# A change to a kernel

A Trainium2 kernel in raw Bass. Each change is traced through the code before it is run; then its result is given, and at the end why.

## The inputs

From the reference program:

~~~python
D_MODEL = 1024
BATCH = 1
SEQ = 512
DEPTH = 2
N_MIXERS = 3
D_FF = 2816
LN_EPS = 1e-5
ALPHA = (2 * DEPTH) ** 0.25
BETA = (8 * DEPTH) ** -0.25
GRID_W = 64
NA_HEADS = 16
NA_HEAD_DIM = D_MODEL // NA_HEADS
NA_ROWS = 8
NA_COLS = 16
NA_QB = 16
HGRN_HEAD_DIM = 128
HGRN_HEADS = D_MODEL // HGRN_HEAD_DIM
HGRN_CHUNK = 64
S5_GROUP_CH = 16
S5_STATE = 64
S5_GROUPS = D_MODEL // S5_GROUP_CH
S5_GROUP_BLOCK = 16
N_NA_LAYERS = (DEPTH + N_MIXERS - 1) // N_MIXERS
N_HGRN_LAYERS = (DEPTH + N_MIXERS - 2) // N_MIXERS
N_S5_LAYERS = (DEPTH + N_MIXERS - 3) // N_MIXERS
kernel_name = 'hybrid_na_hgrn2_s5_macaron_deepnorm_encoder'
_drawn_inputs = setup_inputs
def setup_inputs(seed: int = 0) -> dict:
    key = jax.random.key(seed)
    ks = jax.random.split(key, 24)
    d = D_MODEL
    def nrm(k, shape, s):
        return jax.random.normal(k, shape, jnp.float32) * s
    s5_shape = (N_S5_LAYERS, 2, S5_GROUPS, S5_STATE)
    n_idx = jnp.arange(S5_STATE, dtype=jnp.float32)
    return {
        'x': nrm(ks[0], (BATCH, SEQ, d), 1.0),
        'c': nrm(ks[1], (BATCH, d), 1.0),
        'ada_w': nrm(ks[2], (DEPTH, d, 9 * d), d ** -0.5),
        'ada_b': nrm(ks[3], (DEPTH, 9 * d), 0.01),
        'ln_g': 1.0 + nrm(ks[4], (DEPTH, 3, d), 0.01),
        'ln_b': nrm(ks[5], (DEPTH, 3, d), 0.01),
        'ffn_w_in': nrm(ks[6], (DEPTH, 2, d, 2 * D_FF), d ** -0.5),
        'ffn_w_out': nrm(ks[7], (DEPTH, 2, D_FF, d), BETA * D_FF ** -0.5),
        'na_w_qkv': nrm(ks[8], (N_NA_LAYERS, d, 3 * d), d ** -0.5),
        'na_rpb': nrm(ks[9], (N_NA_LAYERS, NA_HEADS, 2 * NA_ROWS - 1, 2 * NA_COLS - 1), 0.1),
        'na_w_out': nrm(ks[10], (N_NA_LAYERS, d, d), BETA * d ** -0.5),
        'hgrn_w_in': nrm(ks[11], (N_HGRN_LAYERS, d, 5 * d), d ** -0.5),
        'hgrn_lb_logits': nrm(ks[12], (2, DEPTH, d), 0.1),
        'hgrn_norm_g': 1.0 + nrm(ks[13], (N_HGRN_LAYERS, d), 0.01),
        'hgrn_w_out': nrm(ks[14], (N_HGRN_LAYERS, d, d), BETA * d ** -0.5),
        's5_a_re': -0.5 + nrm(ks[15], s5_shape, 0.01),
        's5_a_im': math.pi * n_idx + nrm(ks[16], s5_shape, 0.01),
        's5_log_dt': jax.random.uniform(ks[17], (N_S5_LAYERS, 2, S5_GROUPS), jnp.float32, math.log(1e-3), math.log(1e-1)),
        's5_b_re': nrm(ks[18], (N_S5_LAYERS, S5_GROUPS, S5_STATE, S5_GROUP_CH), (2 * S5_GROUP_CH) ** -0.5),
        's5_b_im': nrm(ks[19], (N_S5_LAYERS, S5_GROUPS, S5_STATE, S5_GROUP_CH), (2 * S5_GROUP_CH) ** -0.5),
        's5_c_re': nrm(ks[20], (N_S5_LAYERS, S5_GROUPS, S5_GROUP_CH, S5_STATE), S5_STATE ** -0.5),
        's5_c_im': nrm(ks[21], (N_S5_LAYERS, S5_GROUPS, S5_GROUP_CH, S5_STATE), S5_STATE ** -0.5),
        's5_d': nrm(ks[22], (N_S5_LAYERS, d), 1.0),
        's5_w_out': nrm(ks[23], (N_S5_LAYERS, d, 2 * d), BETA * d ** -0.5),
    }
def setup_inputs(seed=0):
    import zlib
    import numpy as np
    out = dict(_drawn_inputs(seed))
    spreads = {}
    factors = {'ada_b': 7.337, 'na_rpb': 8.0, 'hgrn_lb_logits': 8.0, 'hgrn_norm_g': 8.0}
    for name, (base, spread) in spreads.items():
        noise = np.random.default_rng([zlib.crc32(name.encode()), seed]).standard_normal(out[name].shape)
        drawn = base * np.exp(spread * noise) if base else spread * noise
        out[name] = jnp.asarray(drawn.astype(out[name].dtype))
    for name, factor in factors.items():
        out[name] = (out[name] * factor).astype(out[name].dtype)
    return out
~~~

## The kernel

This version passes the check below. Parts that the changes do not touch are left out, as marked.

~~~python
from contextlib import ExitStack
import concourse.bass as bass
from concourse import mybir
class Phase:
    def __init__(self, kind, iters, body, kt, ffn=None, layer=None, sub=None, half=None, tile0=0, mixer=None, last=False,
                 per_tile=1, ln=None):
        self.kind, self.iters, self.body, self.kt = kind, iters, body, kt
        self.ffn, self.layer, self.sub, self.half, self.tile0 = ffn, layer, sub, half, tile0
# ... lines 9 to 16 stand in the diff
F32 = mybir.dt.float32
F32R = mybir.dt.float32r
BF16 = mybir.dt.bfloat16
U8 = mybir.dt.uint8
NEG = -3.0e38
T = 512
D = 1024
KT = D // P
F = 2816
FT = F // P
LAYERS = 2
MODS = 9
EPS = 1e-5
ALPHA = (2 * LAYERS) ** 0.25
# ... lines 31 to 33 left out
HD = D // NA_HEADS
# ... lines 35 to 41 left out
RPB_R, RPB_C = 15, 31
TAB_C = 64
HEADS = 8
CH = 64
# ... lines 46 to 51 stand in the diff
        self.w_lo_done = sem("w_lo_done")
        self.unit_done = sem("unit_done")
        self.pair_free = sem("pair_free")
        self.silu_done = sem("silu_done")
# ... lines 56 to 71 left out
        self.norm_done = sem("norm_done")
# ... lines 73 to 81 left out
        self.cols = sem("cols")
        self.x_loaded = sem("x_loaded")
        self.xt_mm = sem("xt_mm")
        self.xt_done = sem("xt_done")
        self.ada_step = sem("ada_step")
        self.acc_out_ready = sem("acc_out_ready")
        self.ada_reduced = sem("ada_reduced")
        self.fin_done = sem("fin_done")
        self.fin_mm = sem("fin_mm")
        self.fin_left = sem("fin_left")
        self.fin_right = sem("fin_right")
        self.out_done = sem("out_done")
        self.tab_zero = sem("tab_zero")
# ... lines 95 to 146 left out
        self.n2_done = sem("n2_done")
        self.hhi_done = sem("hhi_done")
        self.ho_ready = sem("ho_ready")
        self.hconst = sem("hconst")
# ... lines 151 to 157 stand in the diff
    def add(**k):
        phases.append(Phase(**k))
    for ffn in range(4):
        layer, sub = ffn // 2, ffn % 2
        for half, pairs in enumerate(HALF_PAIRS):
            add(kind="in", ffn=ffn, layer=layer, sub=sub, half=half, iters=pairs // 2, body=4, kt=KT, tile0=half * HALF_PAIRS[0])
            add(kind="out", ffn=ffn, layer=layer, sub=sub, half=half, iters=KT // 2, body=4, kt=pairs // 2, tile0=half * HALF_PAIRS[0],
                last=half == 1, per_tile=2, ln=[0, 2, 3, 5][ffn])
        if ffn == 0:
            add(kind="na", iters=NA_HEADS // 2, body=3, kt=KT)
            add(kind="out", ffn=None, mixer="na", iters=KT // 4, body=4, kt=KT, last=True, per_tile=1, ln=1)
# ... lines 169 to 177 stand in the diff
        ph.n = n
        ph.u0, ph.p0, ph.y0, ph.t0 = unit, pair, otile, stat
        ph.uses, ph.last_user = list(uses), list(last_user)
        for s in range(ph.body):
            uses[s] += ph.iters
            last_user[s] = unit + (ph.iters - 1) * ph.body + s
        unit += ph.iters * ph.body
        if ph.kind == "in":
            pair += 2 * ph.iters
        if ph.kind == "out":
# ... lines 188 to 190 left out
    phases[-1].units = unit
    return phases
def build(nc, x_in, c_in, ada_w, ada_b, ln_g, ln_b, ffn_w_in, ffn_w_out, na_w_qkv, na_rpb, na_w_out,
          hgrn_w_in, hgrn_lb_logits, hgrn_norm_g, hgrn_w_out, out):
    phases = plan_phases()
    ctx = ExitStack()
    with ctx:
        def sb(name, shape, dt=F32, where=ctx):
            return where.enter_context(nc.sbuf_tensor(name, shape, dt))
# ... lines 200 to 216 left out
        one = sb("one", [P, 1])
        eps_col = sb("eps_col", [P, 1])
        vec = sb("vec", [P, 3, P])
        c_silu = sb("c_silu", [P, KT])
        mods = sb("mods", [P, LAYERS, MODS, KT])
        A = sb("A", [P, NLN, KT])
        B = sb("B", [P, NLN, KT])
# ... lines 224 to 229 left out
        reg = ExitStack()
        with reg:
            x_tok = sb("x_tok", [P, T // P, D], where=reg)
            boot = [sb(f"boot{i}", [P, D], where=reg) for i in range(7)]
            vrow = sb("vrow", [P, 3, P], where=reg)
        reg = ExitStack()
        with reg:
            g_hi = sb("g_hi", [P, HALF_PAIRS[0], T], F32R, where=reg)
# ... lines 238 to 244 stand in the diff
        with reg:
            ona_hi = sb("ona_hi", [P, KT, T], F32R, where=reg)
            ona_lo = sb("ona_lo", [P, KT, T], F32R, where=reg)
            q_sb = sb("q_sb", [P, GRID, ROWS], where=reg)
# ... lines 249 to 261 left out
        reg = ExitStack()
# ... lines 263 to 288 left out
        ps = ctx.enter_context(nc.psum_tensor("ps", [P, 8, 512], F32))
        S = Semaphores(lambda name: ctx.enter_context(nc.semaphore(name)))
# ... lines 291 to 297 left out
        ada = ada_w.rearrange("l (k p) n -> l k p n", p=P)
        def unit_of(ph, i, s):
            return ph.u0 + ph.body * i + s
        def source(ph, i, s):
            if ph.kind == "in":
                col = (ph.tile0 + s // 2) * P + (F if s % 2 else 0)
                return win[ph.layer, ph.sub, :, :, bass.ds(i * (2 * P) + col, P)]
            if ph.kind == "na":
                return wqkv[0, :, :, bass.ds(i * P + s * D, P)]
            if ph.kind == "hg":
                return whg[0, :, :, bass.ds(i * P + s * D, P)]
            if ph.ffn is None:
                w = wna if ph.mixer == "na" else whgo
                return w[0, :, :, bass.ds(i * (4 * P) + s * P, P)]
            k0 = ph.tile0 + (s % 2) * ph.kt
            return wout[ph.layer, ph.sub, :, k0:k0 + ph.kt, bass.ds(i * (2 * P) + (s // 2) * P, P)]
        def slot_free(eng, sem, ph, i, s):
            if isinstance(i, int) and i == 0:
                if ph.last_user[s] is not None:
# ... lines 317 to 319 left out
        def lot(ph, i, s):
            return i * 16 + 16 * (ph.uses[s] + 1)
        def drive(eng, convert, finish, end, after, ride=None):
            for n, ph in enumerate(phases):
                with eng.Fori(1, ph.iters) as i:
                    for s in range(ph.body):
                        convert(ph, i, s)
                        finish(ph, i - 1, s)
                        if ride is not None and ph.ada is not None:
                            ride(ph, i, s)
                    end(ph, i - 1)
                nxt = phases[n + 1] if n + 1 < len(phases) else None
                for s in range(max(ph.body, 4)):
                    if nxt is not None and s < min(nxt.body, 4):
# ... lines 334 to 340 stand in the diff
                if nxt is not None and nxt.body == 5:
                    convert(nxt, 0, 4)
        def ph_h(ph):
            return [0, 2, 3, 5][ph.ffn]
        def g_base(ph):
            return phases[ph.n - 1].p0
        @block.sync
        def _(sp):
            def load(ph, i, s):
                slot_free(sp, S.w_lo_done, ph, i, s)
# ... lines 351 to 361 stand in the diff
                        sp.wait_ge(S.bias_done, i * 2 + hp - 1)
                    sp.dma_start(tab[hp][:].rearrange("p a b -> p (a b)"),
                                 bass.AP(tensor=table, offset=i * (2 * (RPB_R + 1) * TAB_C) + hp * (RPB_R + 1) * TAB_C,
                                         ap=[[1, QB], [TAB_C, ROWS], [1, ROWS * TAB_C]])).then_inc(S.tab_loaded[hp], 16)
            sp.dma_start(vrow[0:72, 0, :], ada_b[0].rearrange("(r p) -> r p", p=P)).then_inc(S.small_in, 16)
            sp.dma_start(vrow[0:72, 1, :], ada_b[1].rearrange("(r p) -> r p", p=P)).then_inc(S.small_in, 16)
            sp.dma_start(vrow[72:120, 0, :], ln_g.rearrange("l s (r p) -> (l s r) p", p=P)).then_inc(S.small_in, 16)
            sp.dma_start(vrow[72:120, 1, :], ln_b.rearrange("l s (r p) -> (l s r) p", p=P)).then_inc(S.small_in, 16)
# ... lines 370 to 383 stand in the diff
            sp.dma_start(table[:, 0:RPB_R, 16:16 + RPB_C], na_rpb[0]).then_inc(S.tab_in, 16)
            sp.wait_ge(S.tab_in, 16)
            for n, ph in enumerate(phases):
                if ph.kind == "na":
                    sp.wait_ge(S.unit_done, ph.u0)
                    tab_loads(0)
                with sp.Fori(1, ph.iters) as i:
# ... lines 391 to 406 stand in the diff
                sp.wait_ge(S.fin_left, t + 1)
                sp.wait_ge(S.fin_right, t + 1)
                sp.dma_start(out[0, t * P:(t + 1) * P, :], x_tok[:, t, :]).then_inc(S.out_done, 16)
            sp.wait_ge(S.out_done, 16 * (T // P))
        @block.scalar
        def _(act):
            def convert(ph, i, s):
                act.wait_ge(S.w_loaded[s], lot(ph, i, s))
                slot_free(act, S.unit_done, ph, i, s)
                nc.scalar.activation(w_hi[s][:, 0:ph.kt, :], raw[s][:, 0:ph.kt, :], ACT.Copy).then_inc(S.w_hi_done, 1)
            def finish(ph, i, s):
                if ph.kind == "in" and s % 2 == 1:
# ... lines 419 to 422 left out
                if ph.kind == "out" and ph.last and s % ph.per_tile == ph.per_tile - 1:
# ... lines 424 to 428 left out
                if ph.kind == "na":
# ... lines 430 to 434 left out
                    if s == 2:
                        if not (isinstance(i, int) and i == 0):
# ... lines 437 to 442 left out
                if ph.kind == "hg":
                    act.wait_ge(S.unit_done, unit_of(ph, i, s) + 1)
                    bank = ps[:, [0, 1, 2, 0, 1][s], :]
                    if s == 0:
                        if not (isinstance(i, int) and i == 0):
# ... lines 448 to 457 left out
            def wait_heads(i):
                if not (isinstance(i, int) and i == 0):
                    act.wait_ge(S.s_mm, i * 2)
            def end(ph, i):
                if ph.kind == "na":
                    act.wait_ge(S.vkey_mm, i + 1)
                    if not (isinstance(i, int) and i == 0):
# ... lines 465 to 499 left out
            def make_h(n):
                for k in range(KT):
                    act.wait_ge(S.norm_done, n * KT + k + 1)
# ... lines 503 to 505 left out
                    nc.scalar.activation(h_hi[:, k, :], x[:, k, :], ACT.Identity, bias=B[:, n, k:k + 1],
                                         scale=A[:, n, k:k + 1]).then_inc(S.h_hi_done, 1)
            def after(ph):
# ... lines 509 to 517 left out
                else:
                    for k in range(KT):
                        act.wait_ge(S.norm_done, (n + 1) * KT + k + 1)
                        nc.scalar.activation(x[:, k, :], x[:, k, :], ACT.Identity, bias=AB[:, n, k:k + 1],
                                             scale=AG[:, n, k:k + 1]).then_inc(S.fin_done, 1)
                    for t in range(T // P):
                        act.wait_ge(S.fin_mm, 2 * t + 1)
                        nc.scalar.activation(x_tok[:, t, 0:D // 2], ps[:, 2 * t, :], ACT.Copy).then_inc(S.fin_left, 1)
            act.wait_ge(S.vec_done, 1)
            nc.scalar.activation(c_silu[:], ps[:, 6, 2 * P + 40:2 * P + 48], ACT.Silu).then_inc(S.silu_c, 1)
            for k in range(KT):
                act.wait_ge(S.xt_mm, k + 1)
                nc.scalar.activation(x[:, k, :], ps[:, k % 6, :], ACT.Copy, scale=ALPHA).then_inc(S.xt_done, 1)
# ... lines 531 to 538 left out
        def _(dve):
            count = {"cols": 0}
            def col(ins):
                count["cols"] += 1
                ins.then_inc(S.cols, 1)
                dve.wait_ge(S.cols, count["cols"])
            def convert(ph, i, s):
                dve.wait_ge(S.w_hi_done, unit_of(ph, i, s) + 1)
                nc.vector.tensor_tensor(w_lo[s][:, 0:ph.kt, :], raw[s][:, 0:ph.kt, :], w_hi[s][:, 0:ph.kt, :].bitcast(F32),
                                        ALU.subtract).then_inc(S.w_lo_done, 1)
            def finish(ph, i, s):
                if ph.kind == "in" and s % 2 == 1:
# ... lines 551 to 553 left out
                    nc.vector.tensor_tensor(g32[par][:], s_tmp[par][:], ps[:, s, :], ALU.mult).then_inc(S.pair_free, 1)
                    dve.wait_ge(S.pair_free, pair + 3)
                    nc.vector.tensor_scalar(g_hi[:, bass.ds(i * 2 + par, 1)], g32[par][:], 1.0, None, ALU.mult).then_inc(S.g_hi_done, 1)
                    dve.wait_ge(S.g_hi_done, pair + 1)
                    nc.vector.tensor_tensor(g_lo[:, bass.ds(i * 2 + par, 1)], g32[par][:],
                                            g_hi[:, bass.ds(i * 2 + par, 1)].bitcast(F32), ALU.subtract).then_inc(S.g_ready, 1)
                if ph.kind == "out" and s % ph.per_tile == ph.per_tile - 1:
# ... lines 561 to 565 left out
                    if not ph.last:
                        if ph.ln > 0:
                            dve.wait_ge(S.x_ready, KT * ph.ln)
                        nc.vector.scalar_tensor_tensor(out=xo, in0=ps[:, 4 + j % 2, :], scalar=m[:, bass.ds(tile, 1)], in1=xo,
                                                       op0=ALU.mult, op1=ALU.add).then_inc(S.y_read, 1)
                    else:
# ... lines 572 to 576 left out
                        nc.vector.scalar_tensor_tensor(out=zt[j % 2][:], in0=ps[:, 4 + j % 2, :], scalar=m[:, bass.ds(tile, 1)],
                                                       in1=xo, op0=ALU.mult, op1=ALU.add).then_inc(S.y_read, 1)
                        dve.wait_ge(S.y_read, tile + ph.y0 + 3)
                        nc.vector.tensor_scalar(xo, zt[j % 2][:], 1.0, None, ALU.mult).then_inc(S.x_copied, 1)
# ... lines 581 to 585 left out
            def end(ph, i):
                if ph.kind == "na":
                    for hp in range(2):
# ... lines 589 to 600 left out
                        nc.vector.tensor_scalar(p_neg[hp][:], p_max[hp][:], -1.0, None, ALU.mult).then_inc(S.neg_done, 1)
# ... lines 602 to 617 left out
                    nc.vector.tensor_scalar(ona_hi[:, bass.ds(i, 1)], zt[0][:], 1.0, None, ALU.mult).then_inc(S.o_hi_done, 1)
# ... lines 619 to 623 left out
            def hgrn_end(ph, i):
                chunked = [lambda a: a.rearrange("p (c t) -> p c t", t=CH)] * 2
                for d in range(2):
                    n = i * 2 + d
                    dve.wait_ge(S.ev_done, i * 5 + 3 + d)
                    nc.vector.tensor_scalar(f_sig[d][:], f_sig[d][:], lb1[:, d, bass.ds(i, 1)], lb[:, d, bass.ds(i, 1)],
                                            ALU.mult, ALU.add).then_inc(S.f_done, 1)
                    dve.wait_ge(S.f_done, n + 1)
                    nc.vector.tensor_scalar(kk[d][:], f_sig[d][:], -1.0, 1.0, ALU.mult, ALU.add).then_inc(S.k1_done, 1)
                for d in range(2):
# ... lines 634 to 637 left out
                    if not (isinstance(i, int) and i == 0):
                        dve.wait_ge(S.inter_mm, i * 2)
                    nc.vector.tensor_tensor_scan(out=cum[d][:, ::step], data0=keep[d][:, ::step], data1=lg[d][:, ::step],
                                                 initial=0.0, op0=ALU.mult, op1=ALU.add).then_inc(S.cum_done, 1)
# ... lines 642 to 649 left out
                    nxt = b[:, lo:lo + NCH - 1, ref:ref + 1].rearrange("p a b -> p (a b)")
# ... lines 651 to 655 left out
                    nc.vector.tensor_tensor(g, g, nxt, ALU.add).then_inc(S.gs2_done, 1)
                for d in range(2):
# ... lines 658 to 660 left out
                    nc.vector.tensor_tensor(e1[d][:], q_raw[:], e1[d][:], ALU.mult).then_inc(S.qq_done, 1)
                    dve.wait_ge(S.k1_done, n + 1)
                    dve.wait_ge(S.e2_done, n + 1)
                    nc.vector.tensor_tensor(kk[d][:], kk[d][:], lg[d][:], ALU.mult).then_inc(S.kk_done, 1)
                for d in range(2):
# ... lines 666 to 668 left out
                    if not (isinstance(i, int) and i == 0):
# ... lines 670 to 673 left out
                for d in range(2):
# ... lines 675 to 678 left out
                    for m, ch in enumerate(order[:-1]):
# ... lines 680 to 682 left out
                        else:
                            dve.wait_ge(S.st_done, n * (NCH - 1) + m)
                            nc.vector.scalar_tensor_tensor(out=st[d][:, m], in0=st[d][:, m - 1], scalar=gam[d][:, ch:ch + 1],
                                                           in1=new, op0=ALU.mult, op1=ALU.add).then_inc(S.st_done, 1)
                dve.wait_ge(S.hrstd_done, i + 1)
                nc.vector.tensor_tensor(q_raw[:], ps[:, 7, :], q_sig[:], ALU.mult).then_inc(S.n1_done, 1)
                dve.wait_ge(S.n1_done, i + 1)
                dve.wait_ge(S.gs_done, i + 1)
                nc.vector.scalar_tensor_tensor(out=gt_raw[:], in0=q_raw[:], scalar=vec[:, 2, bass.ds(i, 1)], in1=gt_raw[:],
                                               op0=ALU.mult, op1=ALU.mult).then_inc(S.n2_done, 1)
                dve.wait_ge(S.n2_done, i + 1)
                nc.vector.tensor_scalar(ohg_hi[:, bass.ds(i, 1)], gt_raw[:], 1.0, None, ALU.mult).then_inc(S.hhi_done, 1)
# ... lines 695 to 725 stand in the diff
                sc = mods[:, layer, 3 * sub + 1]
                sh = mods[:, layer, 3 * sub]
                t = small[:, 2, 0:KT]
                col(nc.vector.tensor_scalar(t, sc, 1.0, None, ALU.add))
                col(nc.vector.tensor_tensor(A[:, n], g, t, ALU.mult))
                col(nc.vector.tensor_tensor(t, b, t, ALU.mult))
                col(nc.vector.tensor_tensor(B[:, n], t, sh, ALU.add))
            def scale(n, layer, sub):
                col(nc.vector.tensor_scalar(M[:, n], mods[:, layer, 3 * sub + 2], 1.0 if sub == 1 else 0.5, None, ALU.mult))
            def low_parts(n, k):
                dve.wait_ge(S.h_hi_done, n * KT + k + 1)
# ... lines 737 to 759 stand in the diff
                    return
                n = ph.ln
                dve.wait_ge(S.mean2_done, n + 1)
                dve.wait_ge(S.stat_done, 2 * n + 2)
                nc.vector.scalar_tensor_tensor(out=var[:], in0=mean2[:], scalar=-1.0, in1=ps[:, 7, :],
                                               op0=ALU.mult, op1=ALU.add).then_inc(S.var1_done, 1)
                dve.wait_ge(S.var1_done, n + 1)
                nc.vector.tensor_scalar(var[:], var[:], 0.0, EPS, ALU.max, ALU.add).then_inc(S.var_done, 1)
# ... lines 768 to 776 left out
                for k in range(KT):
# ... lines 778 to 780 left out
                    nc.vector.tensor_tensor(x[:, k, :], x[:, k, :], rstd[:], ALU.mult).then_inc(S.norm_done, 1)
                    if k >= 1 and n < NLN - 1:
                        low_parts(n + 1, k - 1)
                if n < NLN - 1:
                    low_parts(n + 1, KT - 1)
                else:
                    for t in range(T // P):
                        dve.wait_ge(S.fin_mm, 2 * t + 2)
                        nc.vector.tensor_copy(x_tok[:, t, D // 2:D], ps[:, 2 * t + 1, :]).then_inc(S.fin_right, 1)
            nc.vector.memset(one[:], 1.0).then_inc(S.const_done, 1)
            nc.vector.memset(eps_col[:], EPS).then_inc(S.const_done, 1)
            nc.vector.memset(mean_w[:], 1.0 / D).then_inc(S.pair_free, 2)
            nc.vector.memset(head_w[:], 1.0 / P).then_inc(S.y_read, 2)
            dve.wait_ge(S.vec_mm, 1)
            for t, cols in enumerate((120, 120, 48)):
                ins = nc.vector.tensor_copy(vec[:, t, 0:cols], ps[:, 6, t * P:t * P + cols])
            ins.then_inc(S.vec_done, 1)
            dve.wait_ge(S.vec_done, 1)
            for dr in range(2):
                l0 = vec[:, 2, 8 + dr * 16:16 + dr * 16]
                l1 = vec[:, 2, 16 + dr * 16:24 + dr * 16]
                mx = small[:, 2, 0:KT]
                col(nc.vector.tensor_tensor(mx, l0, l1, ALU.max))
                col(nc.vector.tensor_tensor(small[:, 0, dr * KT:(dr + 1) * KT], l0, mx, ALU.subtract))
                col(nc.vector.tensor_tensor(small[:, 1, dr * KT:(dr + 1) * KT], l1, mx, ALU.subtract))
            nc.vector.tensor_scalar(AG[:], vec[:, 0, 72:120].rearrange("p (a b) -> p a b", b=KT), ALPHA, None, ALU.mult).then_inc(S.lb_act, 1)
            col(nc.vector.tensor_scalar(AB[:], vec[:, 1, 72:120].rearrange("p (a b) -> p a b", b=KT), ALPHA, None, ALU.mult))
# ... lines 808 to 830 stand in the diff
        @block.gpsimd
        def _(pool):
            nc.gpsimd.memset(ident[:], 0.0).then_inc(S.hconst, 1)
            pool.wait_ge(S.hconst, 1)
# ... lines 835 to 845 left out
            def next_residual(n):
                for k in range(KT):
                    pool.wait_ge(S.h_hi_done, (n + 1) * KT + k + 1)
                    nc.gpsimd.tensor_scalar(x[:, k, :], x[:, k, :], AG[:, n, k:k + 1], AB[:, n, k:k + 1],
                                            ALU.mult, ALU.add).then_inc(S.x_ready, 1)
            def add_up(ph, i, j, tiles):
# ... lines 852 to 854 left out
                nc.gpsimd.tensor_tensor(zsum[:], zsum[:], zt[j % 2][:], ALU.add).then_inc(S.zsum_done, 1)
                pool.wait_ge(S.sq_done, tile + ph.t0 + 1)
                nc.gpsimd.tensor_tensor(qsum[:], qsum[:], sq[:], ALU.add).then_inc(S.qsum_done, 1)
            def make_bias(i):
                for hp in range(2):
                    head = i * 2 + hp
                    pool.wait_ge(S.tab_loaded[hp], i * 16 + 16)
                    if not (isinstance(i, int) and i == 0):
                        pool.wait_ge(S.bias_add, head - 1)
                    for v in range(3):
                        ins = nc.gpsimd.tensor_tensor(bias[hp][:, v].rearrange("p (a b) -> p a b", b=KW),
                                                      tab[hp][:, :, SHIFT[v]:SHIFT[v] + KW], mask[:, v], ALU.add)
                    ins.then_inc(S.bias_done, 1)
            def make_mask():
# ... lines 869 to 872 left out
                for n, (v, j0, j1, step, chan, base) in enumerate(tests):
# ... lines 874 to 878 left out
            def hgrn_constants():
# ... lines 880 to 883 left out
                for d in range(2):
                    first = (CH - 1) * d
                    nc.gpsimd.memset(keep[d][:].rearrange("p (c t) -> p c t", t=CH)[:, :, first:first + 1], 0.0).then_inc(S.hconst, 1)
# ... lines 887 to 907 left out
            def gates(i):
                pool.wait_ge(S.ev_done, i * 5 + 1)
                nc.gpsimd.tensor_tensor(q_raw[:], q_raw[:], q_sig[:], ALU.mult).then_inc(S.qs_done, 1)
                pool.wait_ge(S.ev_done, i * 5 + 5)
                nc.gpsimd.tensor_tensor(gt_raw[:], gt_raw[:], gt_sig[:], ALU.mult).then_inc(S.gs_done, 1)
                for d in range(2):
# ... lines 914 to 919 left out
                    nc.gpsimd.tensor_tensor(part(cum[d][:]), part(e1[d][:]),
                                            gam[d][:, lo:lo + NCH - 1].rearrange("p (a b) -> p a b", b=1).to_broadcast([P, NCH - 1, CH]),
                                            ALU.mult).then_inc(S.qg_done, 1)
            first = True
            for ph in phases:
                if ph.kind == "na":
# ... lines 926 to 928 left out
                    with pool.Fori(1, ph.iters) as i:
                        make_bias(i)
                if ph.kind == "hg":
                    pool.wait_ge(S.unit_done, ph.u0)
                    hgrn_constants()
                    with pool.Fori(0, ph.iters) as i:
                        gates(i)
                if ph.kind == "out" and ph.last:
                    if first:
# ... lines 938 to 941 left out
                        first = False
# ... lines 943 to 945 left out
                    with pool.Fori(0, ph.iters) as i:
# ... lines 947 to 951 left out
        def _(pe):
            def unit(ph, i, s, bank, hi, lo, first, start, stop, ready=None, at0=0):
                pe.wait_ge(S.w_lo_done, unit_of(ph, i, s) + 1)
                for k in range(ph.kt):
                    if ready is not None:
                        pe.wait_ge(ready[0], ready[1] + k + 1)
                    a, b = hi[:, at0 + k, :], lo[:, at0 + k, :]
                    nc.tensor.matmul(ps[:, bank, :], w_hi[s][:, k, :], a, start=start and k == 0, stop=False)
# ... lines 960 to 969 stand in the diff
                    pe.wait_ge(S.v_ready, i + 1)
                    if not (isinstance(i, int) and i == 0):
                        pe.wait_ge(S.pt_ready1, i)
# ... lines 973 to 986 left out
            def scores(i, hp):
                head = i * 2 + hp
                if hp == 1 or not (isinstance(i, int) and i == 0):
                    pe.wait_ge(S.bias_add, head)
                r = slice(64 * hp, 64 * hp + 64)
# ... lines 992 to 1007 left out
            def values(i, hp):
                if hp == 0:
                    if not (isinstance(i, int) and i == 0):
# ... lines 1011 to 1014 left out
                r = slice(64 * hp, 64 * hp + 64)
# ... lines 1016 to 1020 left out
            def hgrn(i, part):
                first = isinstance(i, int) and i == 0
                if part == 0:
                    pe.wait_ge(S.ev_done, i * 5 + 2)
                    if first:
# ... lines 1026 to 1031 left out
                if part in (1, 2):
# ... lines 1033 to 1038 left out
                    half = CH // 2
                    for ch in range(NCH):
# ... lines 1041 to 1043 left out
                        nc.tensor.matmul(ps[key0:key0 + CH, 4, col0 + key0 + late:col0 + key0 + late + half],
                                         kk[d][:, ch * CH:(ch + 1) * CH], e1[d][:, ch * CH + late:ch * CH + late + half],
                                         start=True, stop=True)
                        e = slice(ch * CH + early, ch * CH + early + half)
                        ins = nc.tensor.matmul(ps[key0 + early:key0 + early + half, 4, e], kk[d][:, e], e1[d][:, e],
# ... lines 1049 to 1054 left out
                    for b in range(T // P):
                        c = slice(b * P, (b + 1) * P)
                        ins = nc.tensor.transpose(ps[:, 3, c], kk[d][:, c], ident[:])
                    ins.then_inc(S.kkt_mm, 1)
                if part in (3, 4):
# ... lines 1060 to 1064 left out
                    elif not first:
                        pe.wait_ge(S.st_done, n * (NCH - 1))
                    for ch in range(NCH):
                        r = slice(CH * (ch % 2), CH * (ch % 2 + 1))
                        c = slice((ch // 2) * P, (ch // 2 + 1) * P)
# ... lines 1070 to 1072 left out
                if part == 4:
                    for d in range(2):
                        n = i * 2 + d
                        if d == 0 and not first:
                            pe.wait_ge(S.n1_done, i)
                        pe.wait_ge(S.am_ready, n + 1)
                        for b in range(T // P):
                            c = slice(b * P, (b + 1) * P)
# ... lines 1081 to 1084 left out
                        for m, ch in enumerate(order[1:]):
# ... lines 1086 to 1093 left out
            for t, rows in enumerate((120, 120, 48)):
                ins = nc.tensor.transpose(ps[:, 6, t * P:t * P + rows], vrow[0:rows, t, :], ident[0:rows, 0:rows])
            ins.then_inc(S.vec_mm, 1)
            pe.wait_ge(S.x_loaded, 16 * (T // P))
            for k in range(KT):
                if k >= 6:
                    pe.wait_ge(S.xt_done, k - 5)
# ... lines 1101 to 1126 stand in the diff
                                pe.wait_ge(S.y_read, i * (4 // ph.per_tile) + (ph.y0 + j + 1))
                            if ph.ffn is None:
                                unit(ph, i, s, 4 + j % 2, hi, lo, None, True, True, ready if s == 0 else None)
                            else:
# ... lines 1131 to 1136 stand in the diff
                            nc.tensor.matmul(ps[:, 6 + n, :], mean_w[:], src[:], start=True, stop=True).then_inc(S.stat_done, 1)
                if ph.kind == "na":
                    def proj(i, s):
                        if isinstance(i, int):
# ... lines 1141 to 1147 left out
                    with pe.Fori(1, ph.iters) as i:
# ... lines 1149 to 1151 left out
                    for s in range(3):
                        attend(ph.iters - 1, s)
                if ph.kind == "hg":
                    banks = [0, 1, 2, 0, 1]
                    def proj(i, s):
                        u = i * 5 + s
                        if not isinstance(i, int) or s >= 3:
                            pe.wait_ge(S.ev_done, u - [1, 1, 4, 2, 2][s])
                        unit(ph, i, s, banks[s], h_hi, h_lo, None, True, True, (S.h_ready, 4 * KT) if isinstance(i, int) and s == 0 else None)
                    for s in range(5):
                        proj(0, s)
                    with pe.Fori(1, ph.iters) as i:
# ... lines 1164 to 1170 left out
                    for s in range(5):
                        hgrn(ph.iters - 1, s)
            for t in range(T // P):
                for half in range(2):
                    for k in range(4):
                        kt = half * 4 + k
                        if t == 0:
                            pe.wait_ge(S.fin_done, kt + 1)
                        ins = nc.tensor.transpose(ps[:, 2 * t + half, k * P:(k + 1) * P], x[:, kt, t * P:(t + 1) * P], ident[:])
# ... lines 1180 to 1201 left out
~~~

## The check

Each version is built for the chip and then run in the instruction-level simulator with its race detector on. The run must end, and the outputs must be finite and agree with the reference within bounds. A version can fail by a data race, a semaphore race, a deadlock, NaN or inf, wrong values, a read of memory that it has not written, or a refusal by the build. The simulator fills memory that was never written with NaN and refuses most reads of bytes that still belong to an earlier tile. The race detector takes semaphore waits and drains, with what follows from them, as order. Queue order serves between TensorE's matmuls and transposes, except in the row-tile case below; on another engine it does not order a compute instruction's write after an earlier compute instruction's read, whatever the distance. It also counts as data races, when nothing orders them, two engines on one PSUM bank and 32-partition quadrant, reads included; two matmuls from different row tiles of one tiling mode into one bank and quadrant; and two Pool instructions in which different Q7 cores both read or both write the same 16 partitions, the cores being counted from each operand's start partition. A wait on an engine's compute instruction covers its earlier compute instructions. Most reads of SBUF or PSUM bytes last written under another tensor's name are refused, padding included.

## Change 1, to the kernel above

~~~diff
--- before.py
+++ after.py
@@ -9,8 +9,8 @@
         self.mixer, self.last, self.per_tile, self.ln = mixer, last, per_tile, ln
         self.ada = None
 class AdaRide:
-    def __init__(self, slot0, first):
-        self.slot0, self.first = slot0, first
+    def __init__(self, ride0, layer, half0, start=0):
+        self.ride0, self.layer, self.half0, self.start = ride0, layer, half0, start
 P = 128
 ALU = mybir.AluOpType
 ACT = mybir.ActivationFunctionType
@@ -46,6 +46,8 @@
 NCH = T // CH
 HALF_PAIRS = [12, 10]
 NLN = 6
+HM = D // 2
+HT = HM // P
 class Semaphores:
     def __init__(self, sem):
         self.w_hi_done = sem("w_hi_done")
@@ -151,7 +153,7 @@
         self.am_zero = sem("am_zero")
         self.w_loaded = [sem(f"w_loaded{s}") for s in range(5)]
         self.boot_loaded = [sem(f"boot_loaded{s}") for s in range(7)]
-        self.ada_loaded = [sem(f"ada_loaded{s}") for s in range(2)]
+        self.ada_loaded = [sem(f"ada_loaded{s}") for s in range(4)]
         self.tab_loaded = [sem(f"tab_loaded{s}") for s in range(2)]
 def plan_phases():
     phases = []
@@ -169,9 +171,12 @@
         if ffn == 2:
             add(kind="hg", iters=HEADS, body=5, kt=KT)
             add(kind="out", ffn=None, mixer="hg", iters=KT // 4, body=4, kt=KT, last=True, per_tile=1, ln=4)
-    phases[0].ada = AdaRide(slot0=2, first=[(0, 2 + i) for i in range(6)])
-    phases[2].ada = AdaRide(slot0=8, first=[(1, i) for i in range(4)] + [(0, 8)])
-    phases[8].ada = AdaRide(slot0=13, first=[(1, 4 + i) for i in range(5)])
+    half, ride = [4, 0], 0
+    for n, layer, start in ((0, 0, 0), (1, 0, 0), (2, 0, 1), (6, 1, 0), (7, 1, 0), (8, 1, 0), (11, 1, 1)):
+        phases[n].ada = AdaRide(ride - start, layer, half[layer] - start, start)
+        half[layer] += phases[n].iters - start
+        ride += phases[n].iters - start
+    assert half == [2 * MODS, 2 * MODS]
     unit = pair = otile = stat = 0
     uses, last_user = [0] * 5, [None] * 5
     for n, ph in enumerate(phases):
@@ -238,7 +243,7 @@
             g_lo = sb("g_lo", [P, HALF_PAIRS[0], T], F32R, where=reg)
             s_tmp = [sb(f"s_tmp{i}", [P, T], where=reg) for i in range(2)]
             g32 = [sb(f"g32_{i}", [P, T], where=reg) for i in range(2)]
-            ada_raw = [sb(f"ada_raw{i}", [P, D], where=reg) for i in range(2)]
+            ada_raw = [sb(f"ada_raw{i}", [P, 2, HM], where=reg) for i in range(4)]
             acc = sb("acc", [P, D], where=reg)
             acc_out = sb("acc_out", [P, D], where=reg)
         reg = ExitStack()
@@ -334,7 +339,7 @@
                         convert(nxt, 0, s)
                     if s < ph.body:
                         finish(ph, ph.iters - 1, s)
-                    if ride is not None and nxt is not None and nxt.ada is not None and s < 4:
+                    if ride is not None and nxt is not None and nxt.ada is not None and nxt.ada.start == 0 and s < 4:
                         ride(nxt, 0, s)
                 end(ph, ph.iters - 1)
                 after(ph)
@@ -351,11 +356,15 @@
                 if ph.kind == "hg" and s == 4 and isinstance(i, int):
                     sp.wait_ge(S.unit_done, ph.u0)
                 sp.dma_start(raw[s][:, 0:ph.kt, :], source(ph, i, s)).then_inc(S.w_loaded[s], 16)
-            def ada_loads(ph, i, s, at):
-                layer, m = at
-                for k in (2 * s, 2 * s + 1):
-                    sp.wait_ge(S.ada_step, (i + ph.ada.slot0) * 8 + k - 1)
-                    sp.dma_start(ada_raw[k % 2][:], ada[layer, k, :, bass.ds(m * D, D)]).then_inc(S.ada_loaded[k % 2], 16)
+            def ada_loads(ph, i, s):
+                ride = i + ph.ada.ride0
+                if not (isinstance(ride, int) and ride == 0):
+                    if s == 3:
+                        sp.wait_ge(S.acc_out_ready, ride + 2)
+                    else:
+                        sp.wait_ge(S.ada_step, (ride + 1) * (KT - 1) + 2 * s + 2)
+                sp.dma_start(ada_raw[s][:], ada[ph.ada.layer, 2 * s:2 * s + 2, :, bass.ds((i + ph.ada.half0) * HM, HM)].rearrange("k p n -> p k n")
+                             ).then_inc(S.ada_loaded[s], 16)
             def tab_loads(i):
                 for hp in range(2):
                     if not isinstance(i, int):
@@ -370,14 +379,22 @@
             sp.dma_start(vrow[0:8, 2, :], hgrn_norm_g.rearrange("l (r p) -> (l r) p", p=P)).then_inc(S.small_in, 16)
             sp.dma_start(vrow[8:40, 2, :], hgrn_lb_logits.rearrange("a l (r p) -> (a l r) p", p=P)).then_inc(S.small_in, 16)
             sp.dma_start(vrow[40:48, 2, :], c_in.rearrange("b (r p) -> (b r) p", p=P)).then_inc(S.small_in, 16)
-            for t in range(T // P):
-                sp.dma_start(x_tok[:, t, :], x_in[0, t * P:(t + 1) * P, :]).then_inc(S.x_loaded, 16)
             for k in range(2 * KT):
-                if k >= 7:
-                    sp.wait_ge(S.ada_step, k - 6)
-                sp.dma_start(boot[k % 7][:], ada[0, k % KT, :, (k // KT) * D:(k // KT + 1) * D]).then_inc(S.boot_loaded[k % 7], 16)
-                if k in (3, 6, 9, 12):
-                    load(phases[0], 0, k // 3 - 1)
+                if k == 14:
+                    sp.wait_ge(S.acc_out_ready, 1)
+                elif k >= 7:
+                    sp.wait_ge(S.ada_step, k - 6 - k // 15)
+                two = ada[0, k % KT, :, 0:2 * D].rearrange("p (m h c) -> p m h c", m=2, h=2)
+                sp.dma_start(boot[k % 7][:].rearrange("p (m c) -> p m c", m=2), two[:, :, k // KT, :]).then_inc(S.boot_loaded[k % 7], 16)
+                if k == 3:
+                    for t in range(T // P):
+                        sp.dma_start(x_tok[:, t, :], x_in[0, t * P:(t + 1) * P, :]).then_inc(S.x_loaded, 16)
+                if k == 11:
+                    load(phases[0], 0, 0)
+            for s in range(1, 4):
+                load(phases[0], 0, s)
+            for s in range(4):
+                ada_loads(phases[0], 0, s)
             sp.wait_ge(S.tab_zero, 1)
             sp.dma_start(table[:].rearrange("h r c -> (h r) c").rearrange("(a b) c -> a (b c)", b=2), zsum[:, 0:2 * TAB_C]).then_inc(S.tab_init, 16)
             sp.wait_ge(S.tab_init, 16)
@@ -391,16 +408,15 @@
                     for s in range(ph.body):
                         load(ph, i, s)
                         if ph.ada is not None:
-                            layer, m = ph.ada.first[0]
-                            ada_loads(ph, i - 1, s, (layer, i - 1 + m))
+                            ada_loads(ph, i, s)
                     if ph.kind == "na":
                         tab_loads(i)
                 nxt = phases[n + 1] if n + 1 < len(phases) else None
                 for s in range(4):
                     if nxt is not None and s < nxt.body:
                         load(nxt, 0, s)
-                    if ph.ada is not None:
-                        ada_loads(ph, ph.iters - 1, s, ph.ada.first[-1])
+                    if nxt is not None and nxt.ada is not None and nxt.ada.start == 0:
+                        ada_loads(nxt, 0, s)
                 if nxt is not None and nxt.body == 5:
                     load(nxt, 0, 4)
             for t in range(T // P):
@@ -695,31 +711,41 @@
                 dve.wait_ge(S.hhi_done, i + 1)
                 nc.vector.tensor_tensor(ohg_lo[:, bass.ds(i, 1)], gt_raw[:], ohg_hi[:, bass.ds(i, 1)].bitcast(F32),
                                         ALU.subtract).then_inc(S.ho_ready, 1)
-            def ada_steps(slot, k, w, arrived):
+            def ada_steps(slot, k, w, width, arrived):
                 dve.wait_ge(*arrived)
                 if k == 0:
                     if not (isinstance(slot, int) and slot == 0):
                         dve.wait_ge(S.acc_out_ready, slot)
-                    nc.vector.tensor_scalar(acc[:], w, c_silu[:, 0:1], None, ALU.mult).then_inc(S.ada_step, 1)
-                else:
-                    dve.wait_ge(S.ada_step, slot * 8 + k)
-                    nc.vector.scalar_tensor_tensor(out=acc[:], in0=w, scalar=c_silu[:, k:k + 1], in1=acc[:],
+                    nc.vector.tensor_scalar(acc[:, 0:width], w, c_silu[:, 0:1], None, ALU.mult).then_inc(S.ada_step, 1)
+                    return
+                dve.wait_ge(S.ada_step, slot * (KT - 1) + k)
+                if k < KT - 1:
+                    nc.vector.scalar_tensor_tensor(out=acc[:, 0:width], in0=w, scalar=c_silu[:, k:k + 1], in1=acc[:, 0:width],
                                                    op0=ALU.mult, op1=ALU.add).then_inc(S.ada_step, 1)
-                if k == KT - 1:
-                    dve.wait_ge(S.ada_step, slot * 8 + 8)
-                    if not (isinstance(slot, int) and slot == 0):
-                        dve.wait_ge(S.ada_reduced, slot)
-                    nc.vector.tensor_copy(acc_out[:], acc[:]).then_inc(S.acc_out_ready, 1)
+                    return
+                if not (isinstance(slot, int) and slot == 0):
+                    dve.wait_ge(S.ada_reduced, slot)
+                nc.vector.scalar_tensor_tensor(out=acc_out[:, 0:width], in0=w, scalar=c_silu[:, k:k + 1], in1=acc[:, 0:width],
+                                               op0=ALU.mult, op1=ALU.add).then_inc(S.acc_out_ready, 1)
             def ride_ada(ph, i, s):
+                ride = i + ph.ada.ride0
                 for k in (2 * s, 2 * s + 1):
-                    slot = i + ph.ada.slot0
-                    uses = (slot - 2) * 4 + k // 2 + 1
-                    ada_steps(slot, k, ada_raw[k % 2][:], (S.ada_loaded[k % 2], uses * 16))
-            def take_mods(slot, many, layer, m):
-                o = mods[:, layer, m:m + many].rearrange("p a b -> p (a b)")
-                dve.wait_ge(S.ada_reduced, slot + many)
-                col(nc.vector.tensor_tensor(o, ps[:, 7, slot * KT:(slot + many) * KT],
-                                            vec[:, layer, m * KT:(m + many) * KT], ALU.add))
+                    ada_steps(ride + 2, k, ada_raw[s][:, k % 2, :], HM, (S.ada_loaded[s], ride * 16 + 16))
+            def take_mods(ph):
+                rows = range(ph.ada.start, ph.iters)
+                layer, h0 = ph.ada.layer, ph.ada.half0 + ph.ada.start
+                c0, c1 = h0 * HT, (h0 + len(rows)) * HT
+                dve.wait_ge(S.ada_reduced, ph.ada.ride0 + ph.iters + 2)
+                col(nc.vector.tensor_tensor(mods[:, layer].rearrange("p a b -> p (a b)")[:, c0:c1],
+                                            ps[:, 7, layer * MODS * KT + c0:layer * MODS * KT + c1], vec[:, layer, c0:c1], ALU.add))
+            def boot_columns(h):
+                c = slice(h * HT, (h + 1) * HT)
+                dve.wait_ge(S.ada_reduced, h + 1)
+                col(nc.vector.tensor_tensor(mods[:, 0, 0:2, c], ps[:, 7, 0:2 * KT].rearrange("p (m k) -> p m k", k=KT)[:, :, c],
+                                            vec[:, 0, 0:2 * KT].rearrange("p (m k) -> p m k", k=KT)[:, :, c], ALU.add))
+                col(nc.vector.tensor_scalar(A[:, 0, c], mods[:, 0, 1, c], 1.0, 1.0 / ALPHA, ALU.add, ALU.mult))
+                dve.wait_ge(S.xt_done, KT)
+                nc.vector.tensor_copy(B[:, 0, c], mods[:, 0, 0, c]).then_inc(S.norm_done, HT)
             def columns(n, layer, sub):
                 g = vec[:, 0, 72 + (n - 1) * KT:72 + n * KT]
                 b = vec[:, 1, 72 + (n - 1) * KT:72 + n * KT]
@@ -737,23 +763,21 @@
                 nc.vector.tensor_tensor(h_lo[:, k, :], h32[k % 2][:], h_hi[:, k, :].bitcast(F32), ALU.subtract).then_inc(S.h_ready, 1)
             def after(ph):
                 if ph.ada is not None:
+                    take_mods(ph)
                     if ph.n == 0:
-                        take_mods(2, 6, 0, 2)
                         scale(0, 0, 0)
+                    if ph.n == 2:
                         columns(1, 0, 1)
                         scale(1, 0, 1)
                         columns(2, 0, 2)
-                    if ph.n == 2:
-                        dve.wait_ge(S.ada_reduced, 13)
-                        take_mods(8, 4, 1, 0)
-                        take_mods(12, 1, 0, 8)
                         scale(2, 0, 2)
+                    if ph.n == 6:
                         columns(3, 1, 0)
                         scale(3, 1, 0)
                     if ph.n == 8:
-                        take_mods(13, 5, 1, 4)
                         columns(4, 1, 1)
                         scale(4, 1, 1)
+                    if ph.n == 11:
                         columns(5, 1, 2)
                         scale(5, 1, 2)
                 if ph.kind != "out" or not ph.last:
@@ -808,23 +832,28 @@
             col(nc.vector.tensor_copy(AG[:, NLN - 1], vec[:, 0, 112:120]))
             col(nc.vector.tensor_copy(AB[:, NLN - 1], vec[:, 1, 112:120]))
             dve.wait_ge(S.silu_c, 1)
-            for m in range(2):
-                for k in range(KT):
-                    g = m * KT + k
-                    ada_steps(m, k, boot[g % 7][:], (S.boot_loaded[g % 7], 16 * (g // 7 + 1)))
+            def boot_step(g):
+                ada_steps(g // KT, g % KT, boot[g % 7][:], D, (S.boot_loaded[g % 7], 16 * (g // 7 + 1)))
+            for g in range(KT):
+                boot_step(g)
             dve.wait_ge(S.lb_act, 2)
             col(nc.vector.tensor_tensor(small[:, 2], small[:, 0], small[:, 1], ALU.add))
             col(nc.vector.reciprocal(small[:, 3], small[:, 2]))
             col(nc.vector.tensor_tensor(lb[:].rearrange("p a b -> p (a b)"), small[:, 1], small[:, 3], ALU.mult))
             col(nc.vector.tensor_scalar(lb1[:], lb[:], -1.0, 1.0, ALU.mult, ALU.add))
-            for s in range(4):
-                convert(phases[0], 0, s)
-            take_mods(0, 2, 0, 0)
-            col(nc.vector.tensor_scalar(A[:, 0], mods[:, 0, 1], 1.0, 1.0 / ALPHA, ALU.add, ALU.mult))
-            dve.wait_ge(S.xt_done, KT)
-            nc.vector.tensor_copy(B[:, 0], mods[:, 0, 0]).then_inc(S.norm_done, KT)
-            for k in range(KT):
+            boot_step(KT)
+            boot_step(KT + 1)
+            boot_columns(0)
+            for g in range(2, KT):
+                boot_step(KT + g)
+                if g in (4, 5, 6):
+                    low_parts(0, g - 4)
+            convert(phases[0], 0, 0)
+            boot_columns(1)
+            for k in range(3, KT):
                 low_parts(0, k)
+                if k in (4, 5, 6):
+                    convert(phases[0], 0, k - 3)
             for s in range(4):
                 ride_ada(phases[0], 0, s)
             drive(dve, convert, finish, end, after, ride_ada)
@@ -960,10 +989,17 @@
                     nc.tensor.matmul(ps[:, bank, :], w_hi[s][:, k, :], b, start=False, stop=False)
                     ins = nc.tensor.matmul(ps[:, bank, :], w_lo[s][:, k, :], a, start=False, stop=stop and k == ph.kt - 1)
                 ins.then_inc(S.unit_done, 1)
-            def reduce_ada(slot):
-                pe.wait_ge(S.acc_out_ready, slot + 1)
+            def reduce_boot(h):
+                pe.wait_ge(S.acc_out_ready, h + 1)
                 for k in range(KT):
-                    ins = nc.tensor.matmul(ps[:, 7, bass.ds(slot * KT + k, 1)], acc_out[:, k * P:(k + 1) * P], one[:], start=True, stop=True)
+                    at = (k // HT) * KT + h * HT + k % HT
+                    ins = nc.tensor.matmul(ps[:, 7, at:at + 1], acc_out[:, k * P:(k + 1) * P], one[:], start=True, stop=True)
+                ins.then_inc(S.ada_reduced, 1)
+            def reduce_ada(ph, i):
+                pe.wait_ge(S.acc_out_ready, i + ph.ada.ride0 + 3)
+                for k in range(HT):
+                    at = (i + ph.ada.half0) * HT + ph.ada.layer * MODS * KT + k
+                    ins = nc.tensor.matmul(ps[:, 7, bass.ds(at, 1)], acc_out[:, k * P:(k + 1) * P], one[:], start=True, stop=True)
                 ins.then_inc(S.ada_reduced, 1)
             def attend(i, part):
                 if part == 0:
@@ -1101,26 +1137,26 @@
                 for t in range(T // P):
                     ins = nc.tensor.transpose(ps[:, k % 6, t * P:(t + 1) * P], x_tok[:, t, k * P:(k + 1) * P], ident[:])
                 ins.then_inc(S.xt_mm, 1)
-            reduce_ada(0)
-            reduce_ada(1)
+            reduce_boot(0)
+            reduce_boot(1)
             h_uses = 0
             for ph in phases:
                 if ph.kind == "in":
-                    with pe.Fori(0, ph.iters) as i:
+                    def units(i):
                         for s in range(4):
                             if s % 2 == 0:
                                 pe.wait_ge(S.pair_free, i * 2 + (ph.p0 + s // 2 + 1))
                             ready = (S.h_ready, ph_h(ph) * KT) if s == 0 and ph.half == 0 else None
                             unit(ph, i, s, s, h_hi, h_lo, None, True, True, ready)
-                        if ph.ada is not None:
-                            reduce_ada(i + ph.ada.slot0)
+                        if ph.ada is not None and not (isinstance(i, int) and i < ph.ada.start):
+                            reduce_ada(ph, i)
                 if ph.kind == "out":
                     if ph.ffn is None:
                         hi, lo = (ona_hi, ona_lo) if ph.mixer == "na" else (ohg_hi, ohg_lo)
                         ready = (S.o_ready, 0) if ph.mixer == "na" else (S.ho_ready, 0)
                     else:
                         hi, lo = g_hi, g_lo
-                    with pe.Fori(0, ph.iters) as i:
+                    def units(i):
                         for s in range(4):
                             j = s // ph.per_tile
                             if s % ph.per_tile == 0:
@@ -1131,6 +1167,14 @@
                                 a = (s % 2) * ph.kt
                                 unit(ph, i, s, 4 + j % 2, hi, lo, None, s % 2 == 0, s % 2 == 1,
                                      (S.g_ready, a + g_base(ph)) if s < 2 else None, a)
+                        if ph.ada is not None and not (isinstance(i, int) and i < ph.ada.start):
+                            reduce_ada(ph, i)
+                if ph.kind in ("in", "out"):
+                    peeled = ph.ada is not None and ph.ada.start == 1
+                    if peeled:
+                        units(0)
+                    with pe.Fori(1 if peeled else 0, ph.iters) as i:
+                        units(i)
                     if ph.last:
                         for n, (sem, src) in enumerate(((S.zsum_done, zsum), (S.qsum_done, qsum))):
                             pe.wait_ge(sem, ph.t0 + KT + 1 + n)
~~~

### Trace

1. Hunks in order.
- `AdaRide` gets `ride0, layer, half0, start`; `HM`=512, `HT`=4.
- `ada_loaded`: 4 semaphores.
- `plan_phases`: rides on phases 0, 1, 2, 6, 7, 8, 11.
- `ada_raw`: four `[P,2,HM]` tiles.
- `drive`: ride 0 of the next phase only if `start == 0`.
- SP `ada_loads`: new waits on `ada_step`, `acc_out_ready`.
- SP boot: strided loads, `x_tok` and weight loads moved, ride 0 prefetched.
- SP phase loop: `ada_loads(ph, i, s)`.
- DVE: last step writes `acc_out`, 7 `ada_step` per slot; `take_mods` and `boot_columns` read bank 7.
- DVE `after`: `columns`/`scale` moved.
- DVE boot reordered.
- PE `reduce_boot`, `reduce_ada` write bank 7.
- PE loops: reduces in "out" phases, peeled trip.

2. Plan. Phases: 0 in, 1 out, 2 in, 3 out, 4 na, 5 out, 6 in, 7 out, 8 in, 9 out, 10 hg, 11 out (hg), 12–15. Iterations: 6, 4, 5 for in0, out0, in1; the mixer out has 2. Rides: 0–5, 6–9, 10–13 (`ride0`=9), 14–19, 20–23, 24–28, 29 (`ride0`=28). Layer 0 halves 4→10→14→18; layer 1 0→6→10→15→16... phase 11 with `KT // 4` = 2 iterations and start 1 adds one, giving 16, which disagrees with the `assert`. This needs resolving.

3. Resolving the index. `ffn == 0` adds four phases (0–3), then na (4) and out (5). `ffn == 1` adds 6–9 with no mixer after it. `ffn == 2` adds 10–13, so hg is 14 and its out is 15. Step 2 was wrong: phase 10 is in, phase 11 is the first-half FFN out with `KT // 2` = 4 iterations. Start 1 adds 3: 15+3 = 18, and the assert holds. Phase 11 has `ride0`=28, `half0`=14, rides 29–31.

4. Counts. Slot = ride+2. Step k<7 leaves `ada_step` at 7·slot+k+1, and step k waits for 7·slot+k, the previous step. Step 7 waits for 7·slot+7, writes `acc_out`, and raises `acc_out_ready` to slot+1. Step 0 of the next slot waits `acc_out_ready >= slot`, which covers step 7's read of `acc`. Step 7 waits `ada_reduced >= slot`; PE's reduce of slot−1 brings it to slot, covering the read of `acc_out`. PE waits ride+3 = slot+1. All agree.

5. SP reuse of `ada_raw[s]`. The previous readers are steps 2s, 2s+1 of slot ride+1. The count after step 2s+1 is 7(ride+1)+2s+2, exactly the wait; for s=3 step 7 gives `acc_out_ready` = ride+2. One load per ride per semaphore gives `ride * 16 + 16`. Ride 10 is phase 2 at i=1, where `ride` is an expression and the wait is 77+2s+2: correct.

6. Boot loads. k=7..13 wait k−6 = 1..7, the steps that read `boot[0..6]`. k=14 reuses `boot[0]`, read by g=7, and waits `acc_out_ready >= 1`. k=15 reuses `boot[1]`, read by g=8, slot 1 step 0, count 8 = 15−6−1. Contents: `acc` holds (m, c) for half h; `reduce_boot` block k is m=k//4, column m·8+h·4+k%4, matching `mods`.

7. Aliasing at the prefetch: `for s in range(4): ada_loads(phases[0], 0, s)` has `ride == 0`, so no wait stands inside it. `ada_raw` lives in the second `reg` region, which starts where `x_tok`, `boot`, `vrow` start. Bytes from the base: `x_tok` 0–16 KiB, `boot[0..6]` 16–44 KiB, `vrow` 44–45.5 KiB. Second region: `g_hi` 24 KiB, `g_lo` 24 KiB, `s_tmp` 4, `g32` 4, so `ada_raw` begins at 56 KiB. It lies past 45.5 KiB and touches nothing live. `acc` and `acc_out` move to 72–80 KiB, 8 KiB higher. The persistent tiles are left out, so the total cannot be formed.

8. Aliasing after mixers. Ride 14 is loaded in phase 5's tail, with the na region overlapping `ada_raw`. `ona_hi`/`ona_lo` take 0–32 KiB; the na tiles after `q_sb` are left out. Before its s=0 load SP has `load(nxt, 0, 0)` with `slot_free` on `w_lo_done` for phase 5's last trip of slot 0, unit 4 of the phase. DVE did that convert in `Fori(1, 2)`, after `end(na, last)`, which follows waits on the attention results. That orders the DMA after na's DVE work and what it waited on; whether every na reader is covered rests on unseen lines. Phase 11's rides precede hg.

9. Bank 7 across "out" phases. PE now writes bank 7 during phase 1 while DVE read it in `take_mods(0)`. That read is in `after(0)`, with a `col` wait. The first phase-1 reduce is ride 6. In `drive`, the tail loop runs `ride(nxt, 0, s)` for s=0..3 before `after(ph)`. So DVE finishes ride 6 and raises `acc_out_ready` to 9 before it issues `take_mods(0)`. Is PE's `reduce_ada(ph1, 0)` ordered against that read?

10. PE's waits in phase 1, trip 0: `w_lo_done` for units converted in that same tail, before `after(0)`; `y_read >= y0+j+1` = 1, 2, met by the initial memset's +2; `g_ready` up to 12, raised by `finish` in the tail; `acc_out_ready >= 0+6+3` = 9, raised by ride 6. Every one is raised before `take_mods(0)` on DVE. In the other direction, `take_mods(0)` waits `ada_reduced >= 0+6+2` = 8, the reduce of ride 5; ride 6's reduce would make 9. Neither side waits on the other. PE writes `ps[:, 7, 40:44]` and DVE reads `ps[:, 7, 16:40]`, both on all 128 partitions. The Trainium skill, "PSUM — Partial Sum Buffer", states that two engines on one bank and quadrant collide even on disjoint columns, and the check counts that as a data race.

11. Could `unit` add an order? Lines 131–136 and `unit` are printed; only `ready` and `w_lo_done` appear. No hidden wait on `cols` exists in that path, so the pair stays unordered. The same shape recurs at `take_mods(6)` against ride 20 and `take_mods(7)` against ride 24. At 7→8, phase 8 is half 1, so no `h_ready` wait helps. `take_mods(1)` is safe because phase 2 starts at i=1, whose `w_lo_done` follows `after(1)`.

12. An earlier candidate: `boot_columns(0)` reads bank 7, `reduce_boot(1)` writes it. PE waits `acc_out_ready >= 2`, raised by g=15, issued after the `col` wait. Closed. `boot_columns(1)` precedes ride 0, whose `acc_out_ready` gates the next reduce. `norm_done` rises 4 then 8 on one engine; ACT waits k+1, with A and B columns 0–3 ready at 4. The second increment follows `low_parts(0, 2)`, which orders ACT's waits 1–3 but not wait 4. Either increment order is fixed by `col` waits between them, so 4 is reached first; a semaphore complaint is possible but weak.

13. Boot deadlock: `convert(phases[0], 0, 0)` needs the load at k=11, issued earlier; `boot_columns(0)` needs `xt_done` 8, which needs only `x_tok` and PE. ACT's order of converts and `make_h(0)` is left out; if converts 0–3 come first, their loads follow k=15, needing `ada_step` 8, raised by `boot_step(KT)` before `boot_columns(0)`. No cycle.

14. Weighing. Counts and layouts hold; space and ACT's boot order are unseen. The unordered PE write and DVE read on bank 7 at the phase 0→1 boundary exists on every schedule and is met early. The forecast is a data race.

Verdict before the run: it fails with a data race (chance of passing: 10 in 100).

### Result

The version failed with a data race.

~~~text
PsumBankConflict: PSUM bank conflict (core 0): PE WRITE(ps) and the earlier DVE READ(ps) both use PSUM bank 7, partitions 0-31, and nothing orders them: the earlier instruction is DVE instruction #172 and engine PE is only synchronized with DVE instructions through #171.
Prior Instruction I-3362 : DVE TensorTensor wait:S[ada_reduced]>=8 out=[dt.float32@mods_set+16:[[144, 128], [1, 24]]] in=[dt.float32@ps_set+3600:[[4096, 128], [1, 24]], dt.float32@vec_set+16:[[384, 128], [1, 24]]] op=AluOpType.add  update:S[cols]++1
Current Instruction I-6737 :  PE Matmult out=[dt.float32@ps_set:R[PE_tmp_6735][[4096, 128], [1, 1]]] in=[dt.float32@one_set:[[1, 128], [1, 1]], dt.float32@acc_out_set:[[1024, 128], [1, 128]]] start_tensor_calc=True stop_tensor_calc=True tile_size=(128, 128) tile_position=(0, 0) 
~~~

## Trying a fix

Steps 9 to 11 found it: DVE #172 is `take_mods` of phase 0, waiting `ada_reduced` >= 8; PE's I-6737 is ride 6's reduce. Ride 6's last step raises `acc_out_ready` first. The bank read must precede that raise, also for phases 6 and 7.

~~~diff
--- before.py
+++ after.py
@@ -730,4 +730,6 @@
             def ride_ada(ph, i, s):
                 ride = i + ph.ada.ride0
+                if isinstance(i, int) and i == 0 and s == 3 and ph.n > 0 and phases[ph.n - 1].ada is not None:
+                    take_mods(phases[ph.n - 1])
                 for k in (2 * s, 2 * s + 1):
                     ada_steps(ride + 2, k, ada_raw[s][:, k % 2, :], HM, (S.ada_loaded[s], ride * 16 + 16))
@@ -764,5 +766,7 @@
             def after(ph):
                 if ph.ada is not None:
-                    take_mods(ph)
+                    follow = phases[ph.n + 1].ada
+                    if follow is None or follow.start == 1:
+                        take_mods(ph)
                     if ph.n == 0:
                         scale(0, 0, 0)
~~~

The read and its `cols` wait now precede the step that raises `acc_out_ready` to 9, 23 or 27, which PE awaits before writing bank 7. No deadlock is added: that step already waits for `ada_reduced` 8, 22 or 26, exactly the counts of `take_mods`. `take_mods` still runs once per phase. Left-out tile sizes and later phases, where reused bytes may hide a second fault, are the remaining risk. Chance of passing: 80 in 100.

The patched version passed the check.

The run confirms the cure: each moved bank-7 read completes before the raise that releases PE's next write; it was not run on a chip. The try's "must precede that raise" is stricter than the rule: a wait on PE, before its reduce, that covers the completed read would also do. The order added is slightly more than needed. Step 6 of the next phase's ride 0 now also stands behind the last reduce and the read; only step 7 needed that. The moves for phases 6 and 7 were not tested alone.

## Why change 1 failed

The Trainium skill, "PSUM — Partial Sum Buffer", gives the rule that decides the case: two engines on one bank and quadrant need an order, even on disjoint columns.

The kernel before the change had no ride in phase 1; PE's next bank-7 reduce, in phase 2, followed `w_lo_done` increments issued after `take_mods`.

On a chip (not run), the skill states that an overlap raises `PSUM_COLLISION` and colliding reads mostly return wrong data, so `mods` could be corrupted.

The trace in hindsight. The forecast was right. Step 10 decided it; its 8, 9 and columns 16:40 recount correctly. Step 2 misplaced hg; step 3 fixed it. Step 2's list also ends too early, at phase 15: `ffn == 3` adds phases 16 to 19, which carry no ride. Step 11's "Lines 131–136" is false: 1131–1136. Step 10's `y_read` +2 needs `y0` = 0, which holds: `otile` starts at 0 and phase 1 is the first "out" phase.

Step 13 rightly left ACT's order as a condition, but its "needs only `x_tok` and PE" is false: `xt_done` is raised by ACT's activations, which also come after a wait for `vec_done` from DVE. Its "their loads follow k=15" holds for slots 1–3 only; slot 0 is loaded at k=11.

The space doubt of step 7 is settled by the build. Step 12's doubt on `norm_done` falls away: the second increment is ordered after the first, which the waits counted, and that is enough. The na aliasing of step 8 did not fail in the patched version, which leaves those lines alone. Step 11's recurrences at rides 20 and 24 were never reached in the failing version; the patched version takes the mods of phases 6 and 7 before the raises of those rides, so it lacks them.

To carry over. When a software-pipelined loop lets the next phase's first producer signal be raised before the previous phase's PSUM read-out, check whether the matmul that signal releases writes the same bank and quadrant. Disjoint columns do not protect it; either the read-out must complete before the signal is raised, or PE needs a wait that covers the read's completion.
